# A change to a kernel

A Trainium2 kernel in raw Bass. Each change is traced through the code before it is run; then its result is given, and at the end why.

## The inputs

From the reference program:

~~~python
D_MODEL = 1024
BATCH = 1
SEQ = 1024
DEPTH = 1
DEC_BATCH = 8
DEC_SEQ = 8
PAST_LEN = 1024
PAGE_SIZE = 128
D_MIX = D_MODEL
HEAD_DIM = 64
H_GLA = (3 * D_MIX) // (8 * HEAD_DIM)
GLA_DK = HEAD_DIM // 2
GLA_DV = HEAD_DIM
GLA_LR = 16
GLA_GATE_NORM = 16.0
GLA_CHUNK = 64
GLA_W = H_GLA * GLA_DV
POOL_WIDTH = D_MIX // 4
POOL_WINDOWS = (2, 4, 8, 16)
POOL_GROUP = POOL_WIDTH // 4
POOL_HIST = 16 - 1
H_FOX = (3 * D_MIX) // (8 * HEAD_DIM)
FOX_W = H_FOX * HEAD_DIM
Q_BLOCK = 128
N_META = 16
EPS = 1e-6
SPLIT_SIZES = (H_GLA * GLA_DK, H_GLA * GLA_DK, GLA_W, GLA_LR, GLA_W,
               POOL_WIDTH, POOL_WIDTH,
               FOX_W, FOX_W, FOX_W, H_FOX, FOX_W)
D_IN = sum(SPLIT_SIZES)
SPLIT_IDX = tuple(sum(SPLIT_SIZES[:i + 1]) for i in range(len(SPLIT_SIZES) - 1))
kernel_name = "hymba_gla_pool_fox_step"
_drawn_inputs = setup_inputs
def setup_inputs(seed: int = 0) -> dict:
    key = jax.random.key(seed)
    ks = jax.random.split(key, 24)
    n_pages = PAST_LEN // PAGE_SIZE
    n_used = DEC_BATCH * n_pages
    n_phys = (n_used * 5) // 4
    nrm = jax.random.normal
    page_table = jax.random.permutation(ks[0], n_phys)[:n_used].reshape(DEC_BATCH, n_pages).astype(jnp.int32)
    fox_bias_base = jnp.linspace(1.0, 4.0, H_FOX)[None, :]
    return {
        "x_prompt": nrm(ks[1], (BATCH, SEQ, D_MODEL), jnp.float32),
        "x_sample": nrm(ks[2], (DEC_BATCH, DEC_SEQ, D_MODEL), jnp.float32),
        "cache_fox_k": nrm(ks[3], (DEPTH, n_phys, PAGE_SIZE, H_FOX, HEAD_DIM), jnp.float32),
        "cache_fox_v": nrm(ks[4], (DEPTH, n_phys, PAGE_SIZE, H_FOX, HEAD_DIM), jnp.float32),
        "cache_fox_logf": jax.nn.log_sigmoid(2.0 + 0.5 * nrm(ks[5], (DEPTH, n_phys, PAGE_SIZE, H_FOX), jnp.float32)),
        "state_gla": 0.5 * nrm(ks[6], (DEPTH, DEC_BATCH, H_GLA, GLA_DK, GLA_DV), jnp.float32),
        "state_pool": nrm(ks[7], (DEPTH, DEC_BATCH, POOL_HIST, POOL_WIDTH), jnp.float32),
        "page_table": page_table,
        "meta_tokens": nrm(ks[8], (N_META, D_MODEL), jnp.float32),
        "norm_pre": 1.0 + 0.05 * nrm(ks[9], (DEPTH, D_MODEL), jnp.float32),
        "norm_post": 1.0 + 0.05 * nrm(ks[10], (DEPTH, D_MODEL), jnp.float32),
        "w_in": nrm(ks[11], (DEPTH, D_MODEL, D_IN), jnp.float32) * D_MODEL ** -0.5,
        "gla_w_up": nrm(ks[12], (DEPTH, GLA_LR, H_GLA * GLA_DK), jnp.float32) * GLA_LR ** -0.5,
        "gla_b_gate": 0.1 * nrm(ks[13], (DEPTH, H_GLA * GLA_DK), jnp.float32),
        "gla_norm": 1.0 + 0.05 * nrm(ks[14], (DEPTH, GLA_DV), jnp.float32),
        "pool_w": nrm(ks[15], (DEPTH, 4, POOL_GROUP, POOL_GROUP), jnp.float32) * POOL_GROUP ** -0.5,
        "pool_scale": 1.0 + 0.1 * nrm(ks[16], (DEPTH, POOL_WIDTH), jnp.float32),
        "fox_b_f": fox_bias_base + 0.3 * nrm(ks[17], (DEPTH, H_FOX), jnp.float32),
        "w_out": nrm(ks[18], (DEPTH, D_MIX, D_MODEL), jnp.float32) * D_MIX ** -0.5,
    }
def setup_inputs(seed=0):
    import zlib
    import numpy as np
    out = dict(_drawn_inputs(seed))
    spreads = {}
    factors = {'cache_fox_logf': 3.956}
    for name, (base, spread) in spreads.items():
        noise = np.random.default_rng([zlib.crc32(name.encode()), seed]).standard_normal(out[name].shape)
        drawn = base * np.exp(spread * noise) if base else spread * noise
        out[name] = __import__('jax').numpy.asarray(drawn.astype(out[name].dtype))
    for name, factor in factors.items():
        out[name] = (out[name] * factor).astype(out[name].dtype)
    return out
~~~

## The kernel

This version passes the check below. Parts that the changes do not touch are left out, as marked.

~~~python
from contextlib import ExitStack
import concourse.bass as bass
from concourse import mybir
F32 = mybir.dt.float32
F32R = mybir.dt.float32r
BF16 = mybir.dt.bfloat16
I32 = mybir.dt.int32
ALU = mybir.AluOpType
ACT = mybir.ActivationFunctionType
AX = mybir.AxisListType
P = 128
D = 1024
KT = D // P
SEQ, NMETA = 1024, 16
NB, TS = 8, 8
LP = NMETA + SEQ
NS = NB * TS
NT = LP + NS
TH = NT // 3
NTILE = SEQ // P
H, HD = 6, 64
DK, DV = 32, 64
LR = 16
PAGE, NPAGE = 128, 8
PAST = PAGE * NPAGE
HIST = 15
CH = 64
NCH = SEQ // CH
EPS = 1e-6
GATE = 1.0 / 16.0
NEG = -1e30
SLOT = 384
W_GQ, W_GK, W_GV, W_LR, W_GG = 0, 192, 384, 768, 784
W_PV, W_PG, W_FQ, W_FK, W_FV, W_FF, W_FG = 1168, 1424, 1680, 2064, 2448, 2832, 2838
CHUNKS = [[(W_LR, 0, LR), (W_FF, LR, H)]]
# ... lines 36 to 45 left out
C_LF, C_GV, C_PV, C_GKA, C_GQA, C_QKB = 0, 1, 4, 6, 7, 8
C_FK, C_FV, C_GG, C_PG, C_FG = 9, 14, 17, 20, 22
NCHUNK = len(CHUNKS)
C_FQ = [12, 13, NCHUNK - 1]
GATES = list(range(C_GG, C_FG + 3))
GBLOCKS = [(NMETA + P * j, P) for j in range(NTILE)] + [(LP, NS), (0, NMETA)]
PIECES = [(NMETA, SLOT), (NMETA + SLOT, SLOT), (NMETA + 2 * SLOT, NT - NMETA - 2 * SLOT)]
# ... lines 53 to 72 left out
STEPS = {1: (1, 10), 4: (2, 24), 5: (17, 24), 6: (14, 24), 8: (12, 24), 13: (8, 20), 14: (12, 24), 16: (6, 24)}
SIDE = side_jobs()
def p1_chunks(j):
    m = NMETA + P * (j + 1)
    n = -(-m // 512)
    edges = [(m * i // n + 15) // 16 * 16 for i in range(n)] + [m]
    return list(zip(edges[:-1], edges[1:]))
QUARTER = 256
QUARTERS = [(p, q) for p in range(3) for q in range(4)]
P1_UNITS = [(j, c) for j in range(NTILE) for c in range(len(p1_chunks(j)))]
def score_width(j):
    return NMETA + P * (j + 1)
def turn_units(p, q):
    return [(p, q, s) for s in range(q + 2)]
SAMPLE_THIRDS = [(0, 344), (344, 688), (688, 1024)]
def sample_keys(b):
    return [("R", ("page_kT", b, i, p)) for i in range(2) for p in range(3)]
def sample_turns(b):
    return [("R", ("s_probsT", b, 0)), ("R", ("s_probsT", b, 1))]
def sample_products(b):
    items = [("R", ("s_attend", b - 1))] if b else []
    items += [("L", (b + 1, i)) for i in range(3)] if 1 <= b < NB - 1 else []
    return items + ([("R", ("s_scores", b, i)) for i in range(3)] if b < NB else [])
def plan():
    order = []
    def scored(p, q):
        return [(p, j, c) for j, c in P1_UNITS if j // 2 == q]
    def score(p, j, c):
        if c + 1 < len(p1_chunks(j)):
            return [("S", ("P1", p, j, c))], []
        return [("S", ("P1", p, j, c)), ("N", (p, j))], [("M", (p, j))]
# ... lines 104 to 133 left out
        after = 2 if q == 3 else 0
# ... lines 135 to 151 left out
            order += exps
            for unit in behind:
                order += TAIL.get(unit, [])
            first = last
    assert not late
    order += [("V", unit) for unit in behind] + [("R", ("sum",) + behind[0][:2])]
    for n, t in enumerate(PROJ):
        if n >= 2:
            order.append(("Y", ("proj", t)))
        if n:
            order.append(("E", ("proj", PROJ[n - 1])))
        order.append(("S", ("proj", t)))
    return order + [("E", ("proj", PROJ[-1]))]
PROJ = [NTILE] + list(range(NTILE))
SAMPLE, FIRST = ("proj", PROJ[0]), ("proj", PROJ[1])
TAIL = {(2, 2, 0): [("W", 0), ("W", 1)], (2, 2, 1): [("X", 0), ("W", 2)],
        (2, 2, 2): [("X", 1), ("X", 2), ("W", 3)], (2, 2, 3): [("X", 3), ("W", 4), ("Y", SAMPLE)],
        (2, 3, 0): [("X", 4), ("W", 5), ("Y", FIRST)], (2, 3, 1): [("X", 5)], (2, 3, 2): [("W", 6)],
        (2, 3, 3): [("X", 6), ("W", 7)], (2, 3, 4): [("X", 7)]}
EARLY_VALUES = 19
PLAN = plan()
RING = [k for c in range(NCHUNK) for k in SIDE[c]] + [k for t, k in PLAN if t == "R"]
RI = {k: i for i, k in enumerate(RING)}
NSIDE = sum(len(SIDE[c]) for c in range(NCHUNK))
SUSERS = [k for t, k in PLAN if t == "S"]
SF = {k: i for i, k in enumerate(SUSERS)}
def slot_of(user):
    return SF[user] % 2
P1S = [k for k in SUSERS if k[0] == "P1"]
TS_ = [k[1:] for k in SUSERS if k[0] == "T"]
TI = {k: i for i, k in enumerate(TS_)}
EXPS = [k for t, k in PLAN if t == "M"]
EI = {k: i for i, k in enumerate(EXPS)}
assert [k for t, k in PLAN if t == "N"] == EXPS and [k for t, k in PLAN if t == "I"] == QUARTERS
def build(nc, a, o):
    with ExitStack() as ctx:
        def sb(name, shape, dt=F32):
            return ctx.enter_context(nc.sbuf_tensor(name, shape, dt))
        def sem(name):
            return ctx.enter_context(nc.semaphore(name))
        YF = sb("YF", [P, 14 * NT])
        Y = YF[:, 0:8 * NT].rearrange("p (s t) -> p s t", t=NT)
        QK = YF[:, 8 * NT:14 * NT].rearrange("p (s t) -> p s t", t=NT)
        xrows = YF[:, 0:9 * D].rearrange("p (t n) -> p t n", n=D)
        VR = sb("VR", [P, 10, 384])
        ident = sb("ident", [P, P])
        identb = sb("identb", [P, P], BF16)
# ... lines 199 to 221 left out
        zstat = small[:, 38:40]
        zvar = small[:, 24:25]
        zhalf = small[:, 0:2]
# ... lines 225 to 228 left out
        f_sum = sb("f_sum", [H, NS])
        f_last = sb("f_last", [H, NB])
        q_odd = sb("q_odd", [P, H * P])
        ptab = sb("ptab", [1, NB * NPAGE], I32)
        pidx = sb("pidx", [NB * NPAGE, 1], I32)
        PS = ctx.enter_context(nc.psum_tensor("PS", [P, 8, 512], F32))
        def stage(*tensors):
            with ExitStack() as s:
                return [s.enter_context(nc.sbuf_tensor(n, d, t)) for n, d, t in tensors]
        region_a = ("RA", [P, 6 * NT], F32)
        RA, wr, wh, wl, xh, xl = stage(
            region_a, ("wr", [P, 2, KT, P], F32), ("wh", [P, 2, KT, P], F32R), ("wl", [P, 2, KT, P], F32R),
            ("xh", [P, KT, NT], F32R), ("xl", [P, KT, NT], F32R))
        _, kpage, pagesB, kT, sprob, q_diag, sprobT0, rows_even, nf_b, PT, rows_odd = stage(
            ("RA2", [P, 6 * NT], F32), ("kpage", [P, NPAGE, 384], F32), ("pagesB", [P, NPAGE, 384], F32),
            ("kT", [P, 3, PAST], F32), ("sprob", [96, 2, PAST + TS], F32), ("q_diag", [P, 3, NB, 32], F32),
            ("sprobT0", [P, NPAGE + 1, 96], F32), ("rows_even", [P, 2 * (score_width(4) + score_width(5))], F32),
            ("nf_b", [P, 2, LP], F32), ("PT", [P, 3, 4 * QUARTER], F32),
            ("rows_odd", [P, 2 * (score_width(6) + score_width(7))], F32))
        wol_a, _, yh0, yl0, yh1, yl1, xres, zout, woh, wol_b, gpost = stage(
            ("wol_a", [P, 6, D], F32R), ("pad_a", [P, 6 * NT - 6 * D], F32),
            ("yh0", [P, KT, P], F32R), ("yl0", [P, KT, P], F32R), ("yh1", [P, KT, P], F32R),
            ("yl1", [P, KT, P], F32R), ("xres", [P, D], F32), ("zout", [P, D], F32),
            ("woh", [P, KT, D], F32R), ("wol_b", [P, 2, D], F32R), ("gpost", [P, D], F32))
        GW = H * DK + 8
        _, wuh, wul, _, low_h, low_l = stage(
            ("pad_c", [P, 2 * NT], F32), ("wuh", [P, GW], F32R), ("wul", [P, GW], F32R),
            ("pad_d", [P, 2 * NT - 2 * GW], F32), ("low_h", [P, NT], F32R), ("low_l", [P, NT], F32R))
        wo_raw_a, _, wo_raw_b = stage(("wo_raw_a", [P, 6, D], F32), ("pad_b", [P, 6 * NT + 8 * D], F32),
                                      ("wo_raw_b", [P, 2, D], F32))
        wo_raw = [wo_raw_a[:, k, :] for k in range(6)] + [wo_raw_b[:, k, :] for k in range(2)]
        yh, yl = [yh0, yh1], [yl0, yl1]
        wol = [wol_a[:, k, :] for k in range(6)] + [wol_b[:, k, :] for k in range(2)]
        E = RA[:, :].rearrange("p (s t) -> p s t", t=NT)
# ... lines 263 to 275 left out
        HX = HIST + TS
# ... lines 277 to 298 left out
        nf_d = nc.dram_tensor("minus_F", [NB, H, PAST + TS], F32, kind="Internal").ap()
        nfp_d = nc.dram_tensor("minus_Fp", [H, LP], F32, kind="Internal").ap()
# ... lines 301 to 310 left out
        d_wo = [sem(f"d_wo{k}") for k in range(KT)]
# ... lines 312 to 325 left out
        s_full = sem("s_full")
        s_free = [sem("s_free0"), sem("s_free1")]
# ... lines 328 to 343 left out
        qdiag_zero, qdiag_done = sem("qdiag_zero"), sem("qdiag_done")
        smax_done, sexp_done = sem("smax_done"), sem("sexp_done")
        wohi_done, wolo_done = sem("wohi_done"), sem("wolo_done")
        yhi_done, ylo_done = sem("yhi_done"), sem("ylo_done")
        zstat_done, y_done = sem("zstat_done"), sem("y_done")
        out_half, half_squared = sem("out_half"), sem("half_squared")
        def place(key):
            i = RI[key]
            if i < NSIDE:
                return 6 + i % 2, ring_free[i % 2], i // 2
            i -= NSIDE
            return 5 + i % 3, ring3_free[i % 3], i // 3
        def bank(key):
            return PS[:, place(key)[0], :]
        def ring_take(pe, key):
            n, free, before = place(key)
            if before:
                pe.wait_ge(free, before)
            elif RI[key] >= NSIDE and n >= 6:
                pe.wait_ge(ring_free[n - 6], (NSIDE + 7 - n) // 2)
            return bank(key)
        def ring_ready(eng, key):
            eng.wait_ge(ring_full, RI[key] + 1)
            return bank(key)
        def freed(key):
            return place(key)[1]
        def drained(eng, key):
            _, free, before = place(key)
            eng.wait_ge(free, before + 1)
        def chunk_width(c):
            return 32 if c == C_LF else P
        def chunk_psum(c):
            return PS[:, 3 * (c % 2):3 * (c % 2) + 3, 0:TH]
        def thirds(ap):
            return ap.rearrange("p (a t) -> p a t", t=TH)
        def chunk_stored(eng, c):
            eng.wait_ge(in_free[c % 2], c // 2 + 1)
        def s_slot(user):
            n = slot_of(user)
            return PS[:, 2 * n:2 * n + 2, :].rearrange("p b t -> p (b t)")
        def s_head(user, i):
            return PS[:, 2 * slot_of(user) + i, :]
        def s_taken(pe, user):
            if SF[user] < 2:
                return
            last = SUSERS[SF[user] - 2]
            if last[0] == "P1":
                pe.wait_ge(p1_done, P1S.index(last) + 1)
            elif last[0] == "T":
                turned(pe, last[1:])
            else:
                s_emptied(pe, last)
        def s_emptied(eng, user):
            eng.wait_ge(s_free[slot_of(user)], PROJ.index(user[1]) // 2 + 1)
        def s_ready(eng, user):
            eng.wait_ge(s_full, SF[user] + 1)
        def head_rows(h):
            return slice(DK * (h % 4), DK * (h % 4) + DK)
        def group_rows(h):
            return slice(0, P) if h < 4 else slice(0, 64)
        def xcols(t):
            return [(0, P, NMETA + P * t)] if t < NTILE else [(0, NS, LP), (NS, NS + NMETA, 0)]
        def n_of(t):
            return P if t < NTILE else NS + NMETA
        def ycol(t):
            return NMETA + P * t if t < NTILE else LP
        def score_rows(j, i):
            rows, m = (rows_even, rows_odd)[j // 2 % 2], score_width(j)
            at = 2 * score_width(j - 1) if j % 2 else 0
            return rows[:, at + i * m:at + i * m + m]
        def exps_done(eng, p, j):
            eng.wait_ge(exp_done, 2 * EI[p, j] + 2)
        def by_act(unit):
            return unit[2] % 2 == 0
        def turned(eng, unit):
            same = [k for k in TS_[:TI[unit] + 1] if by_act(k) == by_act(unit)]
            eng.wait_ge(pt_act if by_act(unit) else pt_dve, len(same))
        def turn_ready(eng, unit):
            s_ready(eng, ("T",) + unit)
            if TI[unit] >= 3:
                eng.wait_ge(pv_done, TI[unit] - 2)
            m = 4 * QUARTER if unit[2] <= unit[1] else QUARTER
            return s_slot(("T",) + unit)[:, 0:m], PT[:, TI[unit] % 3, 0:m]
        def key_blocks(q, s):
            if s == q + 1:
                return [(2 * q + 1, [1])]
            return [(b, [0, 1]) for b in ((NTILE + 1, 0) if s == 0 else (2 * s - 1, 2 * s))]
        def y_quarter(p, q):
            return Y[:, 5 + p, NMETA + QUARTER * q:NMETA + QUARTER * q + QUARTER]
        def o_quarter():
            return PS[:, 4, 0:QUARTER]
        def cache_page(eng, cache, i):
            page = eng.value_load(ptab[0:1, i:i + 1], min_val=0, max_val=cache.shape[0] - 1)
            return cache[bass.ds(page, 1)].rearrange("a p n -> (a p) n")
        XORDER = [NTILE] + list(range(NTILE))
        def x_halves(i):
            t = XORDER[i]
            for half in range(2):
                ks = slice(4 * half, 4 * half + 4)
                src = PS[:, (6, 1)[i % 2] + half, :].rearrange("p (k t) -> p k t", t=P)
                yield 2 * i + half + 1, [(src[:, :, r0:r1], (slice(0, P), ks, slice(col, col + r1 - r0)))
                                         for r0, r1, col in xcols(t)]
        def x_low_done(eng, i):
            eng.wait_ge(xlo_done, 2 * (i + 1))
        def w_low(eng, c):
            eng.wait_ge(whi_done, c + 1)
            if c >= 2:
                eng.wait_ge(in_full, c - 1)
            m = chunk_width(c)
            low = wh[:, 0, :, 32:64] if c == C_LF else wl[:, c % 2, :, 0:m]
            eng.tensor_tensor(low, wr[:, c % 2, :, 0:m], wh[:, c % 2, :, 0:m].bitcast(F32),
                              ALU.subtract).then_inc(wlo_done, 1)
        block = ctx.enter_context(nc.Block())
        w_src = a["w_in"][0].rearrange("(k p) n -> p k n", p=P)
        W_COUNT = []
# ... lines 459 to 462 left out
            def load_x(t):
                if t < NTILE:
                    sp.dma_start(xrows[:, t, :], a["x_prompt"][0, P * t:P * t + P, :]).then_inc(d_x[t], 16)
                else:
                    sp.dma_start(xrows[0:NS, t, :], a["x_sample"].rearrange("b t n -> (b t) n")).then_inc(d_x[t], 16)
                    sp.dma_start(xrows[NS:NS + NMETA, t, :], a["meta_tokens"]).then_inc(d_x[t], 16)
            def load_w(c):
                if c == 0:
                    sp.wait_ge(wz, 1)
                if c >= 2:
                    sp.wait_ge(whi_done, c - 1)
                    sp.wait_ge(wlo_done, c - 1)
                for col, at_, n in CHUNKS[c]:
                    sp.dma_start(wr[:, c % 2, :, at_:at_ + n], w_src[:, :, col:col + n]).then_inc(d_w[c % 2], 16)
# ... lines 477 to 561 left out
            def store_rows(which, src, t, done):
                dp, ds = (o["fox_" + which + x].rearrange("z b t h d -> (z b t) (h d)") for x in "ps")
                if t < NTILE:
                    sp.dma_start(dp[P * t:P * t + P], src[:, t, :]).then_inc(done, 16)
                else:
                    sp.dma_start(dp[P * t:LP], src[0:NMETA, t, :]).then_inc(done, 16)
                    sp.dma_start(ds, src[NMETA:NMETA + NS, t, :]).then_inc(done, 16)
# ... lines 569 to 626 left out
        def _(pool):
            g = pool
            n = [0]
            def link(ins):
                n[0] += 1
                ins.then_inc(pool_step, 1)
                g.wait_ge(pool_step, n[0])
# ... lines 634 to 636 left out
            def keep(ap, pattern, base, mult, fill=0.0, op=ALU.is_ge, last=False):
                ins = g.affine_select(out=ap, in_=ap, compare_op=op, fill=fill, base=base, pattern=pattern,
                                      channel_multiplier=mult)
                if last:
                    ins.then_inc(consts_set, 1)
                else:
                    link(ins)
# ... lines 644 to 694 left out
            def load_values(b, i):
                u = b % 2
                if b >= 2 and i == 0:
                    drained(g, ("s_attend", b - 2))
                for page in range(3 * i, min(3 * i + 3, NPAGE)):
                    g.dma_start(v_pages[u][:, page, :], cache_page(g, v_cache, NPAGE * b + page)).then_inc(d_v[u], 16)
                if i == 2:
                    new = VR[TS * b:TS * b + TS, NTILE, :]
                    g.dma_start(v_new[:, u, :], new).then_inc(d_v[u], 16)
# ... lines 704 to 718 left out
            def load_bias(p):
                for i in range(2):
                    row = nfp_d[2 * p + i:2 * p + i + 1, :]
                    g.dma_start(nf_rows[p][i], row.to_broadcast([P, LP])).then_inc(d_nfq, 16)
            load_bias(1)
            for kind, key in PLAN:
                if kind == "L":
                    load_values(*key)
                elif kind == "N" and key == (1, NTILE - 1):
                    g.wait_ge(p1_done, 2 * len(P1_UNITS))
                    load_bias(2)
            for n_, t in enumerate(PROJ):
                g.wait_ge(yhi_done, n_ + 1)
                m = P if t < NTILE else NS
                g.tensor_tensor(yl[n_ % 2][:, :, 0:m], Y[:, :, ycol(t):ycol(t) + m], yh[n_ % 2][:, :, 0:m].bitcast(F32),
                                ALU.subtract).then_inc(ylo_done, 1)
        @block.scalar
        def _(act):
            n = [0]
            def link(ins):
                n[0] += 1
                ins.then_inc(act_step, 1)
                act.wait_ge(act_step, n[0])
            def x_squares(i):
                t = XORDER[i]
                act.wait_ge(d_x[t], 16 if t < NTILE else 32)
                m = n_of(t)
                if i:
                    act.wait_ge(sq_done, i)
                act.activation(squares[0:m, :], xrows[0:m, t, :], ACT.Square,
                               accum_out=ssq[0:m, t:t + 1]).then_inc(sq_done, 1)
            def x_roots(i, n_):
                t = XORDER[i]
                m = n_of(t)
                act.wait_ge(sq_done, i + n_)
                act.activation(refine[0:m, t:t + n_], ssq[0:m, t:t + n_], ACT.Identity, bias=eps[0:m, :], scale=1.0 / D)
                act.activation(rstd[0:m, t:t + n_], ssq[0:m, t:t + n_], ACT.Sqrt, bias=eps[0:m, :], scale=1.0 / D
                               ).then_inc(rms_done, 1)
            def x_high(i):
                for n_, parts in x_halves(i):
                    act.wait_ge(xt_full, n_)
                    for src, at in parts:
                        ins = act.activation(xh[at], src, ACT.Copy)
                    ins.then_inc(xhi_done, 1)
            def lf_high(t):
                cols = slice(TH * t, TH * t + TH)
                if t < 2:
                    act.wait_ge(lf_full, t + 1)
                else:
                    act.wait_ge(in_full, 1)
                act.activation(low_h[0:64, cols], PS[0:64, 0, 0:TH], ACT.Copy).then_inc(low_high, 1)
            def w_high(c):
                if c >= NCHUNK:
                    return
                act.wait_ge(wg_done, c + 1)
                if c >= 2:
                    act.wait_ge(in_full, c - 1)
                m = chunk_width(c)
                act.activation(wh[:, c % 2, :, 0:m], wr[:, c % 2, :, 0:m], ACT.Copy).then_inc(whi_done, 1)
            act.wait_ge(wz, 1)
            link(act.activation(zstat[:, 0:1], eps[:, :], ACT.Sqrt))
# ... lines 780 to 867 left out
            def store(c):
# ... lines 869 to 891 left out
                elif c in GATES:
                    act.wait_ge(in_full, c + 1)
                    act.wait_ge(o_normed, 3)
                    if GATES.index(c) >= 2:
                        act.wait_ge(gated, GATES.index(c) - 1)
                    act.activation(thirds(gtmp[GATES.index(c) % 2]), src, ACT.Exp, scale=-1.0).then_inc(gexp_done, 1)
                elif C_FV <= c < C_FV + 3:
                    act.wait_ge(in_full, c + 1)
                    if c == C_FV:
                        drained(act, ("sample_state", 0))
                        drained(act, ("sample_state", 1))
                    act.activation(thirds(Y[:, 5 + c - C_FV, :]), src, ACT.Copy).then_inc(done, 1)
            def extra(c):
                if c == 1:
# ... lines 906 to 926 left out
                if c == 12:
                    drained(act, ("sample_out",))
                    drained(act, ("out", 7))
                    for i in range(3):
                        act.activation(E[:, i, NMETA:NT], Y[:, i, NMETA:NT], ACT.Square).then_inc(osq_done, 1)
                if c == 13:
                    for q in range(3):
# ... lines 934 to 946 left out
            def exps(p, j):
                act.wait_ge(nm_done, EI[p, j] + 1)
                if p:
                    act.wait_ge(inv_done, QUARTERS.index((p - 1, j // 2)) + 1)
                for i in range(2):
                    act.activation(score_rows(j, i), score_rows(j, i), ACT.Exp, bias=nm[:, j, i:i + 1],
                                   accum_out=row_sum[:, j, i:i + 1]).then_inc(exp_done, 1)
            def squares_out(user):
                t = user[1]
                n_ = PROJ.index(t)
                m = P if t < NTILE else NS
                low, high = slice(0, D // 2), slice(D // 2, D)
                act.wait_ge(out_half, n_ + 1)
                if n_:
                    act.wait_ge(d_y, 32 * n_)
                act.activation(zout[0:m, low], s_slot(user)[0:m, low], ACT.Square, accum_out=zhalf[0:m, 0:1]
                               ).then_inc(half_squared, 1)
                act.wait_ge(half_squared, 2 * n_ + 1)
                act.activation(zhalf[0:m, 1:2], zhalf[0:m, 0:1], ACT.Identity, bias=eps[0:m, :], scale=1.0 / D)
                s_ready(act, user)
                act.activation(zout[0:m, high], s_slot(user)[0:m, high], ACT.Square, accum_out=zstat[0:m, 0:1]
                               ).then_inc(half_squared, 1)
                act.wait_ge(half_squared, 2 * n_ + 2)
                act.activation(zvar[0:m, :], zstat[0:m, 0:1], ACT.Identity, bias=zhalf[0:m, 1:2], scale=1.0 / D)
                act.activation(zstat[0:m, 1:2], zstat[0:m, 0:1], ACT.Sqrt, bias=zhalf[0:m, 1:2], scale=1.0 / D
                               ).then_inc(zstat_done, 1)
            def wo_high(k):
                if k == 0:
                    drained(act, ("s_attend", NB - 1))
                elif k == 6:
                    s_ready(act, ("T", 2, 2, 3))
                act.wait_ge(d_wo[k], 16)
                act.activation(woh[:, k, :], wo_raw[k], ACT.Copy).then_inc(wohi_done, 1)
            def y_high(n_):
                t = PROJ[n_]
                m = P if t < NTILE else NS
                if t < NTILE:
                    drained(act, ("sum", 2, t // 2))
                else:
                    drained(act, ("s_outT", NB - 1))
                if n_ >= 2:
                    s_ready(act, ("proj", PROJ[n_ - 2]))
                act.activation(yh[n_ % 2][:, :, 0:m], Y[:, :, ycol(t):ycol(t) + m], ACT.Copy).then_inc(yhi_done, 1)
            for kind, key in PLAN:
                if kind == "Y":
                    y_high(PROJ.index(key[1]))
                elif kind == "W":
                    wo_high(key)
                elif kind == "E":
                    squares_out(key)
                elif kind == "M":
                    exps(*key)
                elif kind == "S" and key[0] == "T" and by_act(key[1:]):
                    src, dst = turn_ready(act, key[1:])
                    act.activation(dst, src, ACT.Copy).then_inc(pt_act, 1)
                elif kind != "R":
                    continue
                elif key[0] == "page_kT":
                    _, b, i, p = key
                    src = ring_ready(act, key)
                    act.activation(kT[:, p, 512 * i:512 * i + 512], src, ACT.Copy).then_inc(freed(key), 1)
                elif key[0] == "s_scores" and key[2] == 2:
                    b = key[1]
                    act.wait_ge(smax_done, b + 1)
                    act.activation(sprob[:, b % 2, :], sprob[:, b % 2, :], ACT.Exp, bias=nmax[0:96, b % 2:b % 2 + 1],
                                   accum_out=rsum[0:96, b % 2:b % 2 + 1]).then_inc(sexp_done, 1)
                elif key[0] == "s_probsT":
                    _, b, part = key
# ... lines 1015 to 1018 left out
                    act.activation(sprobT[u][:, 4 * part:4 * part + 4, :],
                                   src[:, 0:384].rearrange("p (g q) -> p g q", g=4), ACT.Copy).then_inc(freed(key), 1)
        @block.vector
        def _(dve):
            dve.memset(PS[:, 0:4, TH:512], 0.0).then_inc(scores_zero, 1)
            n = [0]
            def link(ins):
                n[0] += 1
                ins.then_inc(dve_step, 1)
                dve.wait_ge(dve_step, n[0])
            def rsqrt(r, f):
                link(dve.reciprocal(r, r))
                link(dve.scalar_tensor_tensor(out=f, in0=f, scalar=r, in1=r, op0=ALU.mult, op1=ALU.mult))
                link(dve.tensor_scalar(f, f, -0.5, 1.5, ALU.mult, ALU.add))
# ... lines 1033 to 1047 left out
            def x_low(i):
                for n_, parts in x_halves(i):
                    dve.wait_ge(xhi_done, n_)
                    for src, at in parts:
                        ins = dve.tensor_tensor(xl[at], src, xh[at].bitcast(F32), ALU.subtract)
                    ins.then_inc(xlo_done, 1)
            def lf_rest(t):
                cols = slice(TH * t, TH * t + TH)
                dve.wait_ge(low_high, t + 1)
                dve.tensor_tensor(low_l[0:64, cols], PS[0:64, 0, 0:TH], low_h[0:64, cols].bitcast(F32), ALU.subtract
                                  ).then_inc(lf_low if t < 2 else in_free[0], 1)
            def w_scale(c):
                if c >= NCHUNK:
                    return
                dve.wait_ge(d_w[c % 2], W_COUNT[c])
                if not c:
                    dve.wait_ge(d_gpre, 16)
                m = chunk_width(c)
                w = wr[:, c % 2, :, 0:m]
                dve.tensor_tensor(w, w, gpre[:, :, None].to_broadcast([P, KT, m]), ALU.mult).then_inc(wg_done, 1)
# ... lines 1068 to 1089 left out
            def split_heads(j):
                c0, m = GBLOCKS[j]
                if j >= 2:
                    dve.wait_ge(ring_full, RI[("out", j - 2)] + 1)
                for g, r, n_ in ((0, P, 4), (1, 64, 2)):
                    ins = dve.tensor_tensor(q_heads[j % 2][0:r, 4 * g:4 * g + n_, 0:m],
                                            E[0:r, g, c0:c0 + m][:, None, :].to_broadcast([r, n_, m]),
                                            head_of[0:r, 0:n_, None].to_broadcast([r, n_, m]), ALU.mult)
                ins.then_inc(qheads_done, 1)
# ... lines 1099 to 1242 left out
                def add(dst, src, r, w):
                    for v, pa, pb_, n_, cut in views:
                        t = {"v": v, "a": pa, "b": pb_}
                        ins = dve.tensor_tensor(cut(t[dst], r, 2 * w - 1, n_), cut(t[src], r, 2 * w - 1, n_),
                                                cut(t[src], r, w - 1, n_ - w), ALU.add)
                    link(ins)
# ... lines 1249 to 1336 left out
            def sample_queries():
                dve.wait_ge(qdiag_zero, 1)
                chunk_stored(dve, C_FQ[2])
                for p_ in range(3):
                    for i in range(2):
                        r = slice(64 * i, 64 * i + 64)
                        ins = dve.tensor_copy(q_diag[r, p_, :, TS * i:TS * i + TS],
                                              QK[r, 3 + p_, LP:NT].rearrange("p (b t) -> p b t", t=TS))
                ins.then_inc(qdiag_done, 1)
            def row_max(user):
                _, p, j, c = user
                c0, c1 = p1_chunks(j)[c]
                if (j, c) == (0, 0):
                    dve.wait_ge(d_nfq if p else d_nfp, 32 * max(p, 1))
                    dve.wait_ge(pmax_low, 1)
                s_ready(dve, user)
                for i in range(2):
                    ins = dve.tensor_tensor_reduce(score_rows(j, i)[:, c0:c1], s_head(user, i)[:, 0:c1 - c0],
                                                   nf_rows[p][i][:, c0:c1], 1.0, -3e38, ALU.add, ALU.max,
                                                   pmax[:, j, i, c:c + 1])
                ins.then_inc(p1_done, 1)
            def tile_max(p, j):
                dve.wait_ge(p1_done, P1S.index(("P1", p, j, len(p1_chunks(j)) - 1)) + 1)
                if p:
                    exps_done(dve, p - 1, j)
                dve.tensor_reduce(nm[:, j, :, None], pmax[:, j, :, :], AX.X, ALU.max, negate=True).then_inc(nm_done, 1)
            def inverse(p, q):
                exps_done(dve, p, 2 * q + 1)
                if p:
                    dve.wait_ge(ring_full, RI["sum", p - 1, q] + 1)
                two = slice(2 * q, 2 * q + 2)
                dve.reciprocal(row_inv[:, two, :], row_sum[:, two, :]).then_inc(inv_done, 1)
            def wo_low(k):
                dve.wait_ge(wohi_done, k + 1)
                dve.tensor_tensor(wol[k], wo_raw[k], woh[:, k, :].bitcast(F32), ALU.subtract).then_inc(wolo_done, 1)
            def finish(user):
                t = user[1]
                n_ = PROJ.index(t)
                m = P if t < NTILE else NS
                halves = (slice(0, D // 2), slice(D // 2, D))
                if n_ == 0:
                    dve.wait_ge(d_post, 16)
                for n_half, cols in enumerate(halves):
                    dve.wait_ge(half_squared, 2 * n_ + n_half + 1)
                    ins = dve.tensor_tensor(zout[0:m, cols], s_slot(user)[0:m, cols], gpost[0:m, cols], ALU.mult)
                ins.then_inc(s_free[slot_of(user)], 1)
                s_emptied(dve, user)
                dve.wait_ge(zstat_done, n_ + 1)
                rsqrt(zstat[0:m, 1:2], zvar[0:m, :])
                link(dve.tensor_scalar(zstat[0:m, 1:2], zstat[0:m, 1:2], zvar[0:m, :], None, ALU.mult))
                dve.wait_ge(d_xres, 16 * (n_ + 1))
                for cols in halves:
                    dve.scalar_tensor_tensor(out=zout[0:m, cols], in0=zout[0:m, cols], scalar=zstat[0:m, 1:2],
                                             in1=xres[0:m, cols], op0=ALU.mult, op1=ALU.add).then_inc(y_done, 1)
            for kind, key in PLAN:
                if kind == "E":
# ... lines 1393 to 1410 left out
                if key[0] == "sum":
                    _, p, q = key
                    src = ring_ready(dve, key)
                    dve.wait_ge(o_free, QUARTERS.index((p, q)) + 1)
                    dve.tensor_tensor(y_quarter(p, q), y_quarter(p, q), src[:, 0:QUARTER], ALU.mult
                                      ).then_inc(freed(key), 1)
# ... lines 1417 to 1452 left out
        def _(pe):
            pe.wait_ge(consts_set, 1)
            pe.wait_ge(scores_zero, 1)
            def product(out, parts, rhs_of):
                for k in range(KT):
                    sh, sl = parts(k)
                    mh, ml = rhs_of(k)
                    pe.matmul(out, sh, mh, start=(k == 0), stop=False)
                    pe.matmul(out, sh, ml, start=False, stop=False)
                    ins = pe.matmul(out, sl, mh, start=False, stop=(k == KT - 1))
                return ins
            def x_transposes(i):
                t = XORDER[i]
                m = n_of(t)
                pe.wait_ge(xs_done, i + 1)
                for half in range(2):
                    if i >= 2:
                        pe.wait_ge(xlo_done, 2 * (i - 2) + half + 1)
                    for n_ in range(4):
                        k = 4 * half + n_
                        ins = pe.transpose(PS[:, (6, 1)[i % 2] + half, P * n_:P * n_ + m], xrows[0:m, t, P * k:P * k + P],
                                           ident[0:m, 0:m])
                    ins.then_inc(xt_full, 1)
            def low_rank(t):
                cols = slice(TH * t, TH * t + TH)
                for k in range(KT):
                    both = (PS[0:64, 0, 0:TH], wh[:, 0, k, 0:64], xh[:, k, cols])
                    rest = (PS[0:32, 0, 0:TH], wh[:, 0, k, 0:32], xl[:, k, cols])
                    if k:
                        pe.matmul(*rest, start=False, stop=False)
                    ins = pe.matmul(*both, start=(k == 0), stop=(k == KT - 1))
                    if k == 0:
                        pe.matmul(*rest, start=False, stop=False)
                ins.then_inc(in_full if t == 2 else lf_full, 1)
# ... lines 1487 to 1686 left out
            def page_kT(key):
                _, b, i, p = key
                out = ring_take(pe, key)
                for n_, g in enumerate(range(4 * i, 4 * i + 4)):
                    if p == 0:
                        pe.wait_ge(d_k[g], 16 * (b + 1))
                    ins = pe.transpose(out[:, P * n_:P * n_ + P], kpage[:, g, P * p:P * p + P], ident[:, :])
                ins.then_inc(ring_full, 1)
# ... lines 1695 to 1712 left out
            def sample_probsT(key):
                _, b, part = key
                u = b % 2
                out = ring_take(pe, key)
                pe.wait_ge(sexp_done, b + 1)
                for g in range(4):
                    c0 = PAGE * (4 * part + g)
                    ins = pe.transpose(out[:, 96 * g:96 * g + 96], sprob[:, u, c0:c0 + PAGE], ident[0:96, 0:96])
                if part:
                    ins = pe.transpose(out[0:TS, 384:480], sprob[:, u, PAST:PAST + TS], ident[0:96, 0:96])
                ins.then_inc(ring_full, 1)
# ... lines 1724 to 1737 left out
            def sample_outT(key):
                drained(pe, ("s_attend", key[1]))
                out = ring_take(pe, key)
                pe.transpose(out[:, 0:96], s_rows, ident[0:96, 0:96]).then_inc(ring_full, 1)
            chunk_stored(pe, NCHUNK - 2)
            pe.wait_ge(halves_done, 8)
            def top_scores(user):
# ... lines 1745 to 1755 left out
                if d0 < c1:
                    for part in range(2):
                        for i in range(2):
                            rows = slice(64 * i, 64 * i + 64)
                            ins = pe.matmul(s_head(user, i)[:, d0 - c0:c1 - c0], ident_h[rows, part, :],
                                            mask_neg_h[rows, part, d0 - q0:c1 - q0], start=False, stop=(part == 1))
                ins.then_inc(s_full, 1)
            def turn(user):
                _, p, q, s = user
                s_taken(pe, user)
                out = s_slot(user)
                for a_ in range(2):
# ... lines 1768 to 1770 left out
                    for n_, (b, tiles) in enumerate(key_blocks(q, s)):
# ... lines 1772 to 1774 left out
                        for i in range(2):
                            at = 2 * QUARTER * n_ + P * (len(tiles) * i + tiles.index(a_))
                            ins = pe.transpose(out[0:w, at:at + P], score_rows(j, i)[:, c0:c0 + w], ident[:, :])
                ins.then_inc(s_full, 1)
            def attend(unit):
                p, q, s = unit
# ... lines 1781 to 1795 left out
            def inverse_rows(key):
                _, p, q = key
                out = ring_take(pe, key)
                pe.wait_ge(inv_done, QUARTERS.index((p, q)) + 1)
                for i in range(2):
                    for a_ in range(2):
                        ins = pe.matmul(out[64 * i:64 * i + 64, P * a_:P * a_ + P],
                                        row_inv[:, 2 * q + a_, i:i + 1].to_broadcast([P, HD]), ident[:, :],
                                        start=True, stop=True)
                ins.then_inc(ring_full, 1)
            def project_out(user):
                t = user[1]
                n_ = PROJ.index(t)
                m = P if t < NTILE else NS
                s_taken(pe, user)
                out = s_slot(user)
                pe.wait_ge(yhi_done, n_ + 1)
                pe.wait_ge(ylo_done, n_ + 1)
                pe.wait_ge(wolo_done, KT)
                for half in range(2):
                    cols = slice(512 * half, 512 * half + 512)
                    ins = product(out[0:m, cols], lambda k: (yh[n_ % 2][:, k, 0:m], yl[n_ % 2][:, k, 0:m]),
                                  lambda k: (woh[:, k, cols], wol[k][:, cols]))
                    ins.then_inc((out_half, s_full)[half], 1)
            for key in SIDE[NCHUNK - 1]:
                side(key)
            for kind, key in PLAN:
                if kind == "V":
# ... lines 1824 to 1844 left out
INPUTS = ["x_prompt", "x_sample", "cache_fox_k", "cache_fox_v", "cache_fox_logf", "state_gla", "state_pool",
          "page_table", "meta_tokens", "norm_pre", "norm_post", "w_in", "gla_w_up", "gla_b_gate", "gla_norm",
          "pool_w", "pool_scale", "fox_b_f", "w_out"]
OUTPUTS = [("y_p", (1, SEQ, D)), ("y_s", (NB, TS, D)), ("fox_kp", (1, 1, LP, H, HD)), ("fox_vp", (1, 1, LP, H, HD)),
# ... lines 1849 to 1851 left out
def kernel(**inputs):
# ... lines 1853 to 1857 left out
    for name in INPUTS:
        x = np.ascontiguousarray(inputs[name])
        arrays[f"in_{name}_dram"] = x
        a[name] = nc.dram_tensor(f"in_{name}_dram", x.shape, mybir.dt.from_np(x.dtype), kind="ExternalInput").ap()
    for name, shape in OUTPUTS:
        o[name] = nc.dram_tensor(f"out_{name}_dram", shape, F32, kind="ExternalOutput").ap()
# ... lines 1864 to 1867 left out
~~~

## The check

Each version is built for the chip and then run in the instruction-level simulator with its race detector on. The run must end, and the outputs must be finite and agree with the reference within bounds. A version can fail by a data race, a semaphore race, a deadlock, NaN or inf, wrong values, a read of memory that it has not written, or a refusal by the build. The simulator fills memory that was never written with NaN and refuses most reads of bytes that still belong to an earlier tile.

## Change 1, to the kernel above

~~~diff
--- before.py
+++ after.py
@@ -155,19 +155,17 @@
             first = last
     assert not late
     order += [("V", unit) for unit in behind] + [("R", ("sum",) + behind[0][:2])]
-    for n, t in enumerate(PROJ):
+    for n, t in enumerate(PROJ[1:], 1):
         if n >= 2:
-            order.append(("Y", ("proj", t)))
-        if n:
-            order.append(("E", ("proj", PROJ[n - 1])))
+            order += [("Y", ("proj", t)), ("E", ("proj", PROJ[n - 1]))]
         order.append(("S", ("proj", t)))
     return order + [("E", ("proj", PROJ[-1]))]
 PROJ = [NTILE] + list(range(NTILE))
 SAMPLE, FIRST = ("proj", PROJ[0]), ("proj", PROJ[1])
-TAIL = {(2, 2, 0): [("W", 0), ("W", 1)], (2, 2, 1): [("X", 0), ("W", 2)],
-        (2, 2, 2): [("X", 1), ("X", 2), ("W", 3)], (2, 2, 3): [("X", 3), ("W", 4), ("Y", SAMPLE)],
+TAIL = {(2, 2, 0): [("W", 0), ("W", 1)], (2, 2, 1): [("W", 2)],
+        (2, 2, 2): [("X", 0), ("X", 1), ("W", 3)], (2, 2, 3): [("X", 2), ("X", 3), ("W", 4)],
         (2, 3, 0): [("X", 4), ("W", 5), ("Y", FIRST)], (2, 3, 1): [("X", 5)], (2, 3, 2): [("W", 6)],
-        (2, 3, 3): [("X", 6), ("W", 7)], (2, 3, 4): [("X", 7)]}
+        (2, 3, 3): [("W", 7), ("S", SAMPLE), ("X", 6), ("X", 7)], (2, 3, 4): [("E", SAMPLE)]}
 EARLY_VALUES = 19
 PLAN = plan()
 RING = [k for c in range(NCHUNK) for k in SIDE[c]] + [k for t, k in PLAN if t == "R"]
@@ -177,6 +175,8 @@
 SF = {k: i for i, k in enumerate(SUSERS)}
 def slot_of(user):
     return SF[user] % 2
+OUT_USERS = [k for k in SUSERS if k[0] == "proj"]
+OUT_OF_SLOT = {k: sum(slot_of(o) == slot_of(k) for o in OUT_USERS[:i + 1]) for i, k in enumerate(OUT_USERS)}
 P1S = [k for k in SUSERS if k[0] == "P1"]
 TS_ = [k[1:] for k in SUSERS if k[0] == "T"]
 TI = {k: i for i, k in enumerate(TS_)}
@@ -189,6 +189,10 @@
             return ctx.enter_context(nc.sbuf_tensor(name, shape, dt))
         def sem(name):
             return ctx.enter_context(nc.semaphore(name))
+        def stage(*tensors):
+            with ExitStack() as s:
+                return [s.enter_context(nc.sbuf_tensor(n, d, t)) for n, d, t in tensors]
+        _, wol_a = stage(("pad_y", [P, 8 * NT], F32), ("wol_a", [P, 6, D], F32R))
         YF = sb("YF", [P, 14 * NT])
         Y = YF[:, 0:8 * NT].rearrange("p (s t) -> p s t", t=NT)
         QK = YF[:, 8 * NT:14 * NT].rearrange("p (s t) -> p s t", t=NT)
@@ -232,9 +236,6 @@
         ptab = sb("ptab", [1, NB * NPAGE], I32)
         pidx = sb("pidx", [NB * NPAGE, 1], I32)
         PS = ctx.enter_context(nc.psum_tensor("PS", [P, 8, 512], F32))
-        def stage(*tensors):
-            with ExitStack() as s:
-                return [s.enter_context(nc.sbuf_tensor(n, d, t)) for n, d, t in tensors]
         region_a = ("RA", [P, 6 * NT], F32)
         RA, wr, wh, wl, xh, xl = stage(
             region_a, ("wr", [P, 2, KT, P], F32), ("wh", [P, 2, KT, P], F32R), ("wl", [P, 2, KT, P], F32R),
@@ -245,9 +246,8 @@
             ("sprobT0", [P, NPAGE + 1, 96], F32), ("rows_even", [P, 2 * (score_width(4) + score_width(5))], F32),
             ("nf_b", [P, 2, LP], F32), ("PT", [P, 3, 4 * QUARTER], F32),
             ("rows_odd", [P, 2 * (score_width(6) + score_width(7))], F32))
-        wol_a, _, yh0, yl0, yh1, yl1, xres, zout, woh, wol_b, gpost = stage(
-            ("wol_a", [P, 6, D], F32R), ("pad_a", [P, 6 * NT - 6 * D], F32),
-            ("yh0", [P, KT, P], F32R), ("yl0", [P, KT, P], F32R), ("yh1", [P, KT, P], F32R),
+        _, yh0, yl0, yh1, yl1, xres, zout, woh, wol_b, gpost = stage(
+            ("pad_a", [P, 6 * NT], F32), ("yh0", [P, KT, P], F32R), ("yl0", [P, KT, P], F32R), ("yh1", [P, KT, P], F32R),
             ("yl1", [P, KT, P], F32R), ("xres", [P, D], F32), ("zout", [P, D], F32),
             ("woh", [P, KT, D], F32R), ("wol_b", [P, 2, D], F32R), ("gpost", [P, D], F32))
         GW = H * DK + 8
@@ -347,6 +347,7 @@
         yhi_done, ylo_done = sem("yhi_done"), sem("ylo_done")
         zstat_done, y_done = sem("zstat_done"), sem("y_done")
         out_half, half_squared = sem("out_half"), sem("half_squared")
+        sample_late = sem("sample_late")
         def place(key):
             i = RI[key]
             if i < NSIDE:
@@ -383,6 +384,9 @@
             return PS[:, 2 * n:2 * n + 2, :].rearrange("p b t -> p (b t)")
         def s_head(user, i):
             return PS[:, 2 * slot_of(user) + i, :]
+        def out_part(user, half):
+            r = slice(NS * half, NS * half + NS) if user[1] == NTILE else slice(0, P)
+            return s_head(user, half)[r, :]
         def s_taken(pe, user):
             if SF[user] < 2:
                 return
@@ -394,7 +398,7 @@
             else:
                 s_emptied(pe, last)
         def s_emptied(eng, user):
-            eng.wait_ge(s_free[slot_of(user)], PROJ.index(user[1]) // 2 + 1)
+            eng.wait_ge(s_free[slot_of(user)], OUT_OF_SLOT[user])
         def s_ready(eng, user):
             eng.wait_ge(s_full, SF[user] + 1)
         def head_rows(h):
@@ -727,10 +731,9 @@
                 elif kind == "N" and key == (1, NTILE - 1):
                     g.wait_ge(p1_done, 2 * len(P1_UNITS))
                     load_bias(2)
-            for n_, t in enumerate(PROJ):
+            for n_, t in enumerate(PROJ[1:]):
                 g.wait_ge(yhi_done, n_ + 1)
-                m = P if t < NTILE else NS
-                g.tensor_tensor(yl[n_ % 2][:, :, 0:m], Y[:, :, ycol(t):ycol(t) + m], yh[n_ % 2][:, :, 0:m].bitcast(F32),
+                g.tensor_tensor(yl[n_ % 2][:, :, :], Y[:, :, ycol(t):ycol(t) + P], yh[n_ % 2][:, :, :].bitcast(F32),
                                 ALU.subtract).then_inc(ylo_done, 1)
         @block.scalar
         def _(act):
@@ -959,12 +962,12 @@
                 act.wait_ge(out_half, n_ + 1)
                 if n_:
                     act.wait_ge(d_y, 32 * n_)
-                act.activation(zout[0:m, low], s_slot(user)[0:m, low], ACT.Square, accum_out=zhalf[0:m, 0:1]
+                act.activation(zout[0:m, low], out_part(user, 0), ACT.Square, accum_out=zhalf[0:m, 0:1]
                                ).then_inc(half_squared, 1)
                 act.wait_ge(half_squared, 2 * n_ + 1)
                 act.activation(zhalf[0:m, 1:2], zhalf[0:m, 0:1], ACT.Identity, bias=eps[0:m, :], scale=1.0 / D)
                 s_ready(act, user)
-                act.activation(zout[0:m, high], s_slot(user)[0:m, high], ACT.Square, accum_out=zstat[0:m, 0:1]
+                act.activation(zout[0:m, high], out_part(user, 1), ACT.Square, accum_out=zstat[0:m, 0:1]
                                ).then_inc(half_squared, 1)
                 act.wait_ge(half_squared, 2 * n_ + 2)
                 act.activation(zvar[0:m, :], zstat[0:m, 0:1], ACT.Identity, bias=zhalf[0:m, 1:2], scale=1.0 / D)
@@ -978,18 +981,14 @@
                 act.wait_ge(d_wo[k], 16)
                 act.activation(woh[:, k, :], wo_raw[k], ACT.Copy).then_inc(wohi_done, 1)
             def y_high(n_):
-                t = PROJ[n_]
-                m = P if t < NTILE else NS
-                if t < NTILE:
-                    drained(act, ("sum", 2, t // 2))
-                else:
-                    drained(act, ("s_outT", NB - 1))
+                t = PROJ[1 + n_]
+                drained(act, ("sum", 2, t // 2))
                 if n_ >= 2:
-                    s_ready(act, ("proj", PROJ[n_ - 2]))
-                act.activation(yh[n_ % 2][:, :, 0:m], Y[:, :, ycol(t):ycol(t) + m], ACT.Copy).then_inc(yhi_done, 1)
+                    s_ready(act, ("proj", PROJ[n_ - 1]))
+                act.activation(yh[n_ % 2][:, :, :], Y[:, :, ycol(t):ycol(t) + P], ACT.Copy).then_inc(yhi_done, 1)
             for kind, key in PLAN:
                 if kind == "Y":
-                    y_high(PROJ.index(key[1]))
+                    y_high(PROJ.index(key[1]) - 1)
                 elif kind == "W":
                     wo_high(key)
                 elif kind == "E":
@@ -1367,6 +1366,10 @@
                 two = slice(2 * q, 2 * q + 2)
                 dve.reciprocal(row_inv[:, two, :], row_sum[:, two, :]).then_inc(inv_done, 1)
             def wo_low(k):
+                if k == 0:
+                    s_ready(dve, P1S[-1])
+                elif k == 6:
+                    dve.wait_ge(sample_late, 1)
                 dve.wait_ge(wohi_done, k + 1)
                 dve.tensor_tensor(wol[k], wo_raw[k], woh[:, k, :].bitcast(F32), ALU.subtract).then_inc(wolo_done, 1)
             def finish(user):
@@ -1378,7 +1381,8 @@
                     dve.wait_ge(d_post, 16)
                 for n_half, cols in enumerate(halves):
                     dve.wait_ge(half_squared, 2 * n_ + n_half + 1)
-                    ins = dve.tensor_tensor(zout[0:m, cols], s_slot(user)[0:m, cols], gpost[0:m, cols], ALU.mult)
+                    r = slice(NS, 2 * NS) if t == NTILE and n_half else slice(0, m)
+                    ins = dve.tensor_tensor(zout[0:m, cols], out_part(user, n_half), gpost[r, cols], ALU.mult)
                 ins.then_inc(s_free[slot_of(user)], 1)
                 s_emptied(dve, user)
                 dve.wait_ge(zstat_done, n_ + 1)
@@ -1805,16 +1809,30 @@
                 ins.then_inc(ring_full, 1)
             def project_out(user):
                 t = user[1]
-                n_ = PROJ.index(t)
-                m = P if t < NTILE else NS
                 s_taken(pe, user)
+                if t == NTILE:
+                    drained(pe, ("s_outT", NB - 1))
+                    late_first = [6, 7, 0, 1, 2, 3, 4, 5]
+                    for k in late_first:
+                        pe.wait_ge(d_wo[k], 16)
+                        y = Y[:, k, ycol(t):ycol(t) + NS]
+                        lower = pe.matmul(out_part(user, 0), y, wo_raw[k][:, 0:D // 2], start=(k == 6),
+                                          stop=(k == 5), skip_group_check=True)
+                        upper = pe.matmul(out_part(user, 1), y, wo_raw[k][:, D // 2:D], start=(k == 6),
+                                          stop=(k == 5), skip_group_check=True)
+                        if k == 7:
+                            upper.then_inc(sample_late, 1)
+                    lower.then_inc(out_half, 1)
+                    upper.then_inc(s_full, 1)
+                    return
                 out = s_slot(user)
+                n_ = PROJ.index(t) - 1
                 pe.wait_ge(yhi_done, n_ + 1)
                 pe.wait_ge(ylo_done, n_ + 1)
                 pe.wait_ge(wolo_done, KT)
                 for half in range(2):
                     cols = slice(512 * half, 512 * half + 512)
-                    ins = product(out[0:m, cols], lambda k: (yh[n_ % 2][:, k, 0:m], yl[n_ % 2][:, k, 0:m]),
+                    ins = product(out[:, cols], lambda k: (yh[n_ % 2][:, k, :], yl[n_ % 2][:, k, :]),
                                   lambda k: (woh[:, k, cols], wol[k][:, cols]))
                     ins.then_inc((out_half, s_full)[half], 1)
             for key in SIDE[NCHUNK - 1]:
~~~

### Trace

1. Hunks in order.
 - Plan: `SAMPLE` leaves the final loop. `S` SAMPLE moves to `TAIL[(2,3,3)]`, `E` SAMPLE to (2,3,4), `Y` SAMPLE disappears, X items move later.
 - `OUT_USERS`, `OUT_OF_SLOT`: counts for `s_free`.
 - `stage` moves up. `wol_a` goes to float 8*NT, over `QK`. `pad_a` becomes 6*NT.
 - `sample_late` is a new semaphore; `out_part` selects rows and bank.
 - Pool loop and `y_high`: eight tiles, `yh`/`yl` parity shifted.
 - `squares_out` and `finish` read `out_part`. `wo_low` gains waits at k = 0 and 6.
 - `project_out`: fp32 sample branch.

2. Placement of `wol_a`. NT = 1040+64 = 1104. The first `stage` has pad_y 8*1104 = 8832 floats, then 6*1024 = 6144, ending at 14976. `YF` starts at the same base and has 15456. `QK` is floats 8832 to 15456, so `wol_a` lies wholly within it, with no added space. The later stage has pad_a = 6624, which equals the old 6144 + 480, so `yh0` onward keep their addresses.

3. Is `QK` dead when `wol_a` is written? Readers printed: `sample_queries` (early DVE, same engine as the writer) and the prompt scores on PE, whose bodies are partly left out. `wo_low(0)` has `s_ready(dve, P1S[-1])`, a wait for `s_full` at SF+1. PE matmuls complete in order, and the increment rides on the last score matmul, so all P1 reads are over. Sample scores, if they read new keys in `QK`, precede `s_attend` 7. `wo_low(0)` also waits `wohi_done` 1, and `wo_high(0)` has `drained(act, ("s_attend", NB - 1))`. Both groups of PE readers are covered. The GLA and projection phases are long past.

4. Can the new k = 0 wait stop DVE for ever? It would if X 0 preceded, in the plan, a `row_max` that PE needs before it can reach P1S[-1]. X 0 now sits at (2,2,2), later than before. The part of `plan` that places q = 3 scores against these units is left out, so this stays an unseen placement, not a shown fault.

5. Is `wo_raw` intact for the sample product? Old `wol_a` shared `wo_raw_a`'s bytes; now nothing printed overwrites them. `wo_raw_b` starts at 6D + 6NT + 8D = 6NT+14D. `wol_b` starts at 6NT + 4D + D + D + 8D = 6NT+14D: the same bytes. So `wo_low(6)` and `wo_low(7)` overwrite what PE reads. PE takes k = 6, 7 first and increments `sample_late` on the upper matmul of k = 7. The lower one was issued before and completes before. `wo_low(6)` waits 1, and k = 7 follows on DVE. The subtraction reads and writes in place as before. ACT's `woh` copy is only another reader, ordered against DVE by `wohi_done`.

6. Does the `sample_late` wait close a cycle? In the plan `S` SAMPLE precedes X 6 and X 7. PE there needs its slot, `s_outT` 7 drained, and `d_wo[0..7]`. The slot's previous owner is a turn or P1, evacuated by ACT or DVE at its own earlier place. `d_wo` is loaded by SP under left-out waits; ACT's W 6 and W 7, already earlier in the plan, need the same loads. `s_outT` 7 was needed by ACT at (2,2,3), before the by-ACT turns that follow. No cycle appears.

7. Y for samples. `drained(pe, ("s_outT", NB - 1))` replaces ACT's wait. Its drain carries the evacuating engine's earlier work. The `drained` count for that ring bank is computed by `place`, valid for any waiting engine. Most of the writes to Y are left out; the same wait formerly guarded the same read on ACT, whose own stores to `Y[:, 5 + ...]` were consumed long before.

8. Legality. Stationary Y [128, 64] fp32, moving [128, 512] fp32, output one bank. `out_part(user,0)` is rows 0:64 of bank 2n; `out_part(user,1)` is rows 64:128 of bank 2n+1. `inverse_rows` writes partitions 64:128 in fp32 too. Each bank has `start` only at k = 6 and `stop` at k = 5, so eight products accumulate; `start` clears only that bank. `out_part` for k slots has 64 rows as M = 64.

9. Reading. ACT reads PSUM rows 64:128 and writes `zout[0:64, high]`, starting on quadrants 2 and 0. DVE takes PSUM rows 64:128 and `gpost[64:128]`, output rows 0:64; both inputs start alike, one in PSUM. Is `gpost` filled at 64:128? Tiles of 128 rows use all its rows and `d_post` was awaited at n_ = 0. The sums cover all 1024 columns for the same 64 tokens.

10. `out_half` 1 comes with lower k = 5, `s_full` with upper k = 5. Nine increments of `out_half` still match `n_ + 1` in `squares_out`. DVE's multiplies wait `half_squared` 1 and 2, so ACT and DVE do not share a bank at once for one half.

11. `s_free`: could SAMPLE and a prompt tile miscount? If SAMPLE lies before turn (2,3,4), FIRST takes the same slot as SAMPLE, where index//2+1 would be wrong for it. `OUT_OF_SLOT` counts users of that slot: SAMPLE 1, FIRST 2, next tile in the other slot 1. If SAMPLE follows the turn, alternation gives 1, 1, 2. Both agree with `finish` increments.

12. yh ring. `y_high(0)` FIRST, `y_high(1)` PROJ[2], `y_high(2)` waits `s_ready` of PROJ[1], the reader of buffer 0. The last, n_ = 7, waits PROJ[6], the reader with index 5, same parity. Pool's `yl` write follows `yhi_done`, hence the same wait. PE uses n_ = index-1 and waits n_+1. Plan: Y for index 2..8 plus FIRST gives eight; PE's last waits 8. Sound.

13. Early E SAMPLE. `zout` is at 6NT+5120 to 6144 floats, over `kpage`/`pagesB` (pagesB is 3072 to 6144), whose last reader is `s_attend` 7 or before; ACT waited that in W 0. `zhalf`, `zstat`, `zvar` are columns of `small`; whether `row_inv` or `row_sum` share them is left out, and `inverse_rows` of (2,3) now comes after these writes. Nothing printed shows an overlap. `finish` SAMPLE needs `d_xres` 16; X 7 is already behind it on DVE.

14. Precision: sample uses plain fp32 products instead of the split, finite and no coarser.

15. Weighing: no fault is found in printed lines. The riskiest access is `wol_a` over `QK`, closed by `s_ready(dve, P1S[-1])` and `wohi_done`; next is the in-place `wol_b`, closed by `sample_late`. Residual risk lies in hidden plan order (deadlock) and the `small` columns. The forecast is a pass.

Verdict before the run: it passes the check (chance of passing: 77 in 100).

### Result

The version passed the check. It also gave the right result on a Trainium2 chip.

## Why change 1 passed

A near version read memory that it had not written, or went out of bounds:

~~~text
RuntimeError: Attempt to read data for sbuf tensor wo_raw_a (id: 65) accessed memory that's potentially conflicting with
  - wol_a (line 237, 
~~~

From that version to this one (the hunks that bear on the fault; one other is left out):

~~~diff
--- before.py
+++ after.py
@@ -163,8 +163,8 @@
 PROJ = [NTILE] + list(range(NTILE))
 SAMPLE, FIRST = ("proj", PROJ[0]), ("proj", PROJ[1])
-TAIL = {(2, 2, 0): [("W", 0), ("W", 1)], (2, 2, 1): [("X", 0), ("W", 2)],
-        (2, 2, 2): [("X", 1), ("X", 2), ("W", 3)], (2, 2, 3): [("X", 3), ("W", 4)],
+TAIL = {(2, 2, 0): [("W", 0), ("W", 1)], (2, 2, 1): [("W", 2)],
+        (2, 2, 2): [("X", 0), ("X", 1), ("W", 3)], (2, 2, 3): [("X", 2), ("X", 3), ("W", 4)],
         (2, 3, 0): [("X", 4), ("W", 5), ("Y", FIRST)], (2, 3, 1): [("X", 5)], (2, 3, 2): [("W", 6)],
-        (2, 3, 3): [("X", 6), ("W", 7), ("S", SAMPLE)], (2, 3, 4): [("X", 7), ("E", SAMPLE)]}
+        (2, 3, 3): [("W", 7), ("S", SAMPLE), ("X", 6), ("X", 7)], (2, 3, 4): [("E", SAMPLE)]}
 EARLY_VALUES = 19
 PLAN = plan()
@@ -190,4 +190,8 @@
         def sem(name):
             return ctx.enter_context(nc.semaphore(name))
+        def stage(*tensors):
+            with ExitStack() as s:
+                return [s.enter_context(nc.sbuf_tensor(n, d, t)) for n, d, t in tensors]
+        _, wol_a = stage(("pad_y", [P, 8 * NT], F32), ("wol_a", [P, 6, D], F32R))
         YF = sb("YF", [P, 14 * NT])
         Y = YF[:, 0:8 * NT].rearrange("p (s t) -> p s t", t=NT)
@@ -246,7 +247,6 @@
             ("nf_b", [P, 2, LP], F32), ("PT", [P, 3, 4 * QUARTER], F32),
             ("rows_odd", [P, 2 * (score_width(6) + score_width(7))], F32))
-        wol_a, _, yh0, yl0, yh1, yl1, xres, zout, woh, wol_b, gpost = stage(
-            ("wol_a", [P, 6, D], F32R), ("pad_a", [P, 6 * NT - 6 * D], F32),
-            ("yh0", [P, KT, P], F32R), ("yl0", [P, KT, P], F32R), ("yh1", [P, KT, P], F32R),
+        _, yh0, yl0, yh1, yl1, xres, zout, woh, wol_b, gpost = stage(
+            ("pad_a", [P, 6 * NT], F32), ("yh0", [P, KT, P], F32R), ("yl0", [P, KT, P], F32R), ("yh1", [P, KT, P], F32R),
             ("yl1", [P, KT, P], F32R), ("xres", [P, D], F32), ("zout", [P, D], F32),
             ("woh", [P, KT, D], F32R), ("wol_b", [P, 2, D], F32R), ("gpost", [P, D], F32))
@@ -348,4 +348,5 @@
         zstat_done, y_done = sem("zstat_done"), sem("y_done")
         out_half, half_squared = sem("out_half"), sem("half_squared")
+        sample_late = sem("sample_late")
         def place(key):
             i = RI[key]
@@ -1366,4 +1367,8 @@
                 dve.reciprocal(row_inv[:, two, :], row_sum[:, two, :]).then_inc(inv_done, 1)
             def wo_low(k):
+                if k == 0:
+                    s_ready(dve, P1S[-1])
+                elif k == 6:
+                    dve.wait_ge(sample_late, 1)
                 dve.wait_ge(wohi_done, k + 1)
                 dve.tensor_tensor(wol[k], wo_raw[k], woh[:, k, :].bitcast(F32), ALU.subtract).then_inc(wolo_done, 1)
@@ -1808,11 +1813,14 @@
                 if t == NTILE:
                     drained(pe, ("s_outT", NB - 1))
-                    for k in range(KT):
+                    late_first = [6, 7, 0, 1, 2, 3, 4, 5]
+                    for k in late_first:
                         pe.wait_ge(d_wo[k], 16)
                         y = Y[:, k, ycol(t):ycol(t) + NS]
-                        lower = pe.matmul(out_part(user, 0), y, wo_raw[k][:, 0:D // 2], start=(k == 0),
-                                          stop=(k == KT - 1), skip_group_check=True)
-                        upper = pe.matmul(out_part(user, 1), y, wo_raw[k][:, D // 2:D], start=(k == 0),
-                                          stop=(k == KT - 1), skip_group_check=True)
+                        lower = pe.matmul(out_part(user, 0), y, wo_raw[k][:, 0:D // 2], start=(k == 6),
+                                          stop=(k == 5), skip_group_check=True)
+                        upper = pe.matmul(out_part(user, 1), y, wo_raw[k][:, D // 2:D], start=(k == 6),
+                                          stop=(k == 5), skip_group_check=True)
+                        if k == 7:
+                            upper.then_inc(sample_late, 1)
                     lower.then_inc(out_half, 1)
                     upper.then_inc(s_full, 1)
~~~

The riskiest access is the new PE read of `wo_raw[k]` in `project_out` for the sample tile. In the near version `wol_a` and `wo_raw_a` both began at the base of the staged region, and `("X", 0)` to `("X", 6)` stood before `("S", SAMPLE)`. `wo_low` overwrote the raw weights in place while PE still needed them. The message names `wo_raw_a` against `wol_a`. The reader is likely the sample matmul at k from 0 to 5, since only those slices lie in `wo_raw_a`.

The passing version removes that overlap. `_, wol_a = stage(("pad_y", [P, 8 * NT], F32), ...)` puts `wol_a` at floats 8832 to 14976, inside the dead `QK` part of `YF` (8832 to 15456). `s_ready(dve, P1S[-1])` holds the first write until the last score matmul has completed.

`wol_b` still shares bytes with `wo_raw_b` at 6NT+14D. There PE takes k = 6 and 7 first and raises `sample_late` on the k = 7 upper matmul, and `wo_low(6)` waits for it. `("X", 6)` and `("X", 7)` now follow `("S", SAMPLE)`.

The deciding rule, from the message and the code: the simulator refuses most reads, under the old name, of bytes overwritten under another tile's name and not since rewritten under the old one. Before the change only ACT and DVE read the raw weights, ordered by `wohi_done`.

The trace in hindsight. The forecast was right. Steps 2, 3 and 5 decided it: `wol_a` moved over `QK` after its last score reader, and `sample_late` guards the in-place `wol_b`. Recounted: 8832 + 6144 = 14976, and both late tiles start at 6NT+14D. One phrase of step 1 is false: not all X items move later. X 0 and X 2 move to a later unit, X 6 moves behind W 7 and `S` SAMPLE, X 1, X 3, X 4 and X 5 keep their unit, and X 7 moves earlier, from (2,3,4) to (2,3,3). Nothing in the forecast rests on it. Step 4 (plan order of `P1S[-1]` against X 0), step 7 (who drains `s_outT`) and step 13 (columns of `small`) rested on left-out lines. The simulator pass removes the doubt about a deadlock in step 4 and about a checker-visible overlap in step 13, and the chip result was also right.

To carry over. When a new reader takes raw data that another engine overwrites in place with a derived form, find every tile staged on those bytes and check that each overwrite either moved elsewhere or waits for the new reader's completion. For the new place, check the last reader of the old data as well.
